# Two-layer block with three attention branches and convolution over prompt and samples

A Trainium2 kernel in raw Bass, and a series of changes to it. Each change is traced through the code, then its result is given.

The kernel runs two layers over 256 prompt tokens and 32 sample tokens held feature-major in `xT`, with five engine programs that order themselves only by named semaphores. `sp` streams weight chunks into `raw`; `act` and `dve` split them into high and low parts `w_hi` and `w_lo`, and `pe` sums products of these parts into PSUM banks, three per `k` in `tile`. A `turn` loop runs the attention branches and the convolution, after which two group norms, the `w_out` product and an output norm close the layer. `Counts` computes every wait value: `take` waits for the next count, `give` increments, `skip` passes over counts that another engine consumes, and `per` holds the counts per loop trip, learned in a first build and used in a second.

## The inputs

The reference program's inputs, by name, type and shape:

~~~text
x_prompt: float32 [1, 256, 2048]
x_sample: float32 [8, 4, 2048]
cache_kv: float32 [2, 20, 128, 4, 2, 128]
cache_win: float32 [2, 8, 256, 2, 2, 128]
state_conv: float32 [2, 8, 2, 1024]
page_table: int32 [8, 2]
c_prompt: float32 [1, 2048]
c_sample: float32 [8, 2048]
w_ada: float32 [2, 2048, 6144]
b_ada: float32 [2, 6144]
g_pre: float32 [2, 2048]
w_in: float32 [2, 2048, 7704]
conv_w: float32 [2, 3, 1024]
cmp_pe: float32 [2, 2, 32, 128]
cmp_w1: float32 [2, 2, 4096, 128]
cmp_w2: float32 [2, 2, 128, 128]
g_grp: float32 [2, 2048]
w_out: float32 [2, 2048, 2048]
g_post: float32 [2, 2048]
~~~

## The kernel

This version passes the check below. Parts that the changes do not touch are left out, as marked.

~~~python
from contextlib import ExitStack
import concourse.bass as bass
from concourse import mybir
import numpy as np
F32 = mybir.dt.float32
F32R = mybir.dt.float32r
ALU = mybir.AluOpType
ACT = mybir.ActivationFunctionType
AX_X = mybir.AxisListType.X
P = 128
DEPTH, DM, SEQ, NB, TS = 2, 2048, 256, 8, 4
KT = DM // P
NTS = NB * TS
T = SEQ + NTS
PAST, PAGE = 256, 128
NC_CONV, NH, NKV, HD = 1024, 8, 2, 128
GQA = NH // NKV
N_IN = 4 * NC_CONV + NH * HD + 6 * NKV * HD + 3 * NH + NH * HD
COL_Q, COL_KV = 4 * NC_CONV, 4 * NC_CONV + NH * HD
COL_G = COL_KV + 6 * NKV * HD
COL_Z = COL_G + 3 * NH
NG = 3 * NH
CMP_LEN, STRIDE, NBLK = 32, 16, 15
NSEQ = NB * NKV
ROWS = 1 + NB
EPS, NEG = 1e-6, -1e30
SCALE = float(HD) ** -0.5
CH = 2 * P
N_SELECT, SEL_BLOCK, WINDOW = 8, 64, 512
assert max(-(-SEQ // SEL_BLOCK), N_SELECT) == N_SELECT == max(-(-(PAST + TS) // SEL_BLOCK), N_SELECT)
assert WINDOW > PAST + TS and (NBLK * STRIDE + CMP_LEN - 1) > PAST + TS - 1
C_ID, C_COS, C_SIN, C_TRI = 0, P, P + T, P + 2 * T
C_CMP = C_TRI + P
C_NEW = C_CMP + 2 * NBLK
C_GM = C_NEW + 4 * NTS
C_SUM = C_GM + NG
C_END = C_SUM + ROWS
def shape_constants():
    c = np.zeros((P, C_END), np.float32)
    c[:, C_ID:C_ID + P] = np.eye(P)
    half = HD // 2
    inv = np.power(np.float32(10000.0), -np.arange(half, dtype=np.float32) / np.float32(half))
    pos = np.concatenate([np.arange(SEQ), np.tile(PAST + np.arange(TS), NB)]).astype(np.float32)
    ang = (pos[None, :] * inv[:, None]).astype(np.float32)
    c[:, C_COS:C_COS + T] = np.concatenate([np.cos(ang), np.cos(ang)])
    c[:, C_SIN:C_SIN + T] = np.concatenate([np.sin(ang), -np.sin(ang)])
    r = np.arange(P)
    c[:, C_TRI:C_TRI + P] = np.where(r[None, :] <= r[:, None], 0.0, NEG)
    for i in range(2):
        ends = np.arange(NBLK) * STRIDE + CMP_LEN - 1
        c[:, C_CMP + i * NBLK:C_CMP + (i + 1) * NBLK] = np.where(ends[None, :] <= r[:, None] + i * P, 0.0, NEG)
    for p in range(4):
        for q in range(NTS):
            b, t = q // TS, q % TS
            ok = (b == 2 * p + r // 64) & (t <= r % TS)
            c[:, C_NEW + p * NTS + q] = np.where(ok, 0.0, NEG)
    for col in range(NG):
        head = col // 3
        c[:, C_GM + col] = (head == ((r // 32) % 2) * GQA + (r % 32) // TS) & (r % 32 < GQA * TS)
    for i in range(2 * ROWS):
        c[i, C_SUM + i % ROWS] = 1.0
    return c
class Counts:
    def __init__(self, eng, sems, per):
        self.eng, self.sems, self.per = eng, sems, per
        self.n = {}
        self.loops = []
    def value(self, name):
        v = self.n.get(name, 0)
        for loop, i in self.loops:
            k = self.per.get((name, loop), 0)
            if k:
                v = i * k + v
        return v
    def take(self, name, k=1):
        self.n[name] = self.n.get(name, 0) + k
        return self.sems[name], self.value(name)
    def give(self, name, k=1):
        self.n[name] = self.n.get(name, 0) + k
        return self.sems[name], k
    def same(self, name):
        return self.sems[name], self.value(name)
    def ahead(self, name, k=1):
        return self.sems[name], self.value(name) + k
    def skip(self, name, k=1):
        self.n[name] = self.n.get(name, 0) + k
    def enter(self, loop, i):
        self.loops.append((loop, i))
        return dict(self.n)
    def leave(self, loop, before, trips):
        self.loops.pop()
        for name in self.n:
            d = self.n[name] - before.get(name, 0)
            known = self.per.setdefault((name, loop), d)
            assert known == d, (name, loop, known, d)
            self.n[name] = before.get(name, 0) + trips * d
PROMPT = {s: (s // 3, s % 3) for s in range(12)}
SAMPLE = {0: (0, 0), 2: (0, 1), 4: (0, 2), 7: (1, 0), 9: (1, 1), 11: (1, 2)}
KTURN = {s: pk for s, pk in SAMPLE.items() if pk[1] < 2}
VTURN = {s: pk for s, pk in SAMPLE.items() if pk[1] == 2}
GATE = (1, 2, 0)
SEMS = """apart a_done act_step av_ready b_done bank0 bank1 c_done c_in c_tanh cache0 cache1 cache2 cache3 cache_used cmp_a
cmp_h cmp_put cmp_tanh const_in dve_step fin_put gate_ready graw h_hi h_ready h_s hi_ready kc_got kc_put
kv_done lo_ready mem_set misc_got misc_put mod_row op_got op_put os_got os_put pool_step pt_got pt_put pts_got
pts_put qc_ready qs_ready raw0 raw1 sp_e sp_nm sp_p sp_put sq_free ss_e ss_nm ss_p ss_put ssq_ready stored
stored2 tile_done tp_got tp_put u_put v_ready v_turn vec_in x_back x_in x_put x_spill x_tile xn y_done y_f
y_hi y_hl y_sq ya_ready yb_ready z_t""".split()
def program(nc, per, ins, outs, consts, spill):
    (x_prompt, x_sample, cache_kv, cache_win, state_conv, page_table, c_prompt, c_sample, w_ada, b_ada, g_pre,
     w_in, conv_w, cmp_pe, cmp_w1, cmp_w2, g_grp, w_out, g_post) = ins
    y_p, y_s, kv_p, kv_s, win_p, win_s, conv_p, conv_s = outs
    with ExitStack() as ctx:
        def sb(name, shape, dt=F32):
            return ctx.enter_context(nc.sbuf_tensor(name, shape, dt))
        raw = sb("raw", [P, 2, KT * CH])
        w_hi = sb("w_hi", [P, 2, KT, P], F32R)
        w_lo = sb("w_lo", [P, 2, KT, P], F32R)
        xT = sb("xT", [P, KT * T])
        h_hi = sb("h_hi", [P, KT, T], F32R)
        h_lo = sb("h_lo", [P, KT, T], F32R)
# ... lines 121 to 128 left out
        X = sb("X", [P, 5, 2 * PAGE])
# ... lines 130 to 159 left out
        rawv = [raw[:, s, :].rearrange("p (k n) -> p k n", k=KT) for s in range(2)]
        w1v = [raw[:, s, :].rearrange("p (j n) -> p j n", j=CMP_LEN) for s in range(2)]
        vtmp = vq[:, 0:2 * T].rearrange("p (s t) -> p s t", s=2)
        vcur = vq[:, 0:512].rearrange("p (b i d) -> p b i d", b=2, i=2)
        qc = vq[:, 512:1024].rearrange("p (s t) -> p s t", s=2)
        kwork = X[:, 0:4, :]
        ident = cst[:, C_ID:C_ID + P]
        tri = cst[:, C_TRI:C_TRI + P]
        eps = small[:, 15:16]
        xsrow = X[0:2 * NB, 0:4, :].rearrange("p a b -> p (a b)")
        uorow = X[0:2 + 2 * NB, 0:4, :].rearrange("p a b -> p (a b)")
        ps = [ctx.enter_context(nc.psum_tensor(f"ps{i}", [P, 512], F32)) for i in range(8)]
        proj = [ps[0], ps[1]]
        pmisc, ptr, pS, pSs, pPT, pO = ps[2], ps[3], ps[4], ps[5], ps[6], ps[7]
        pOs = pmisc
        sems = {n: ctx.enter_context(nc.semaphore(n)) for n in SEMS}
        block = ctx.enter_context(nc.Block())
        def apart(eng):
            eng.sem_inc(sems["apart"], 1)
        class Loop:
            def __init__(self, eng, c, name, trips):
                self.eng, self.c, self.name, self.trips = eng, c, name, trips
            def __enter__(self):
                apart(self.eng)
                self.f = self.eng.Fori(0, self.trips)
                i = self.f.__enter__()
                self.before = self.c.enter(self.name, i)
                return i
            def __exit__(self, *a):
                if a[0]:
                    return False
                self.c.leave(self.name, self.before, self.trips)
                return self.f.__exit__(*a)
        @block.sync
        def _(sp):
            c = Counts(sp, sems, per.setdefault("sp", {}))
            sp.dma_start(cst[:, :], consts).then_inc(*c.give("const_in", 16))
            for i in range(2):
                sp.dma_start(raw[:, 0, i * DM:(i + 1) * DM], x_prompt[0, i * P:(i + 1) * P, :]).then_inc(*c.give("x_in", 16))
            sp.dma_start(raw[0:NTS, 1, 0:DM], x_sample.rearrange("b t d -> (b t) d")).then_inc(*c.give("x_in", 16))
            sp.dma_start(raw[0:1, 1, DM:2 * DM], c_prompt).then_inc(*c.give("c_in", 16))
            sp.dma_start(raw[1:ROWS, 1, DM:2 * DM], c_sample).then_inc(*c.give("c_in", 16))
            sp.dma_start(pages[:, :], page_table.rearrange("b (o g) -> o (b g)", o=1)).then_inc(*c.give("const_in", 16))
            sp.wait_ge(*c.same("const_in"))
            def chunk(slot, src):
                sp.wait_ge(*c.take("lo_ready", 2))
                sp.dma_start(raw[:, slot, :], src).then_inc(*c.give(f"raw{slot}", 16))
            def wcols(w, l, col):
                return w[bass.ds(l, 1), :, bass.ds(col, CH)].rearrange("l (k p) n -> p (l k) n", p=P)
            def load_cache(l, b, slot, kind):
                for pg in range(2):
                    if kind == "win":
                        src = cache_win[bass.ds(l, 1), bass.ds(b, 1), pg * PAGE:(pg + 1) * PAGE].rearrange(
                            "l b t c g d -> (l b t) (c g d)")
                    else:
                        apart(sp)
                        page = sp.value_load(pages[0:1, bass.ds(b * 2 + pg, 1)], min_val=0, max_val=cache_kv.shape[1] - 1)
                        lo = 0 if kind == "cmp" else 2
                        src = cache_kv[bass.ds(l, 1), bass.ds(page, 1), :, lo:lo + 2].rearrange(
                            "l n t c g d -> (l n t) (c g d)")
                    sp.dma_start(ring[:, slot, pg, :], src).then_inc(*c.give(f"cache{slot}", 16))
            with Loop(sp, c, "layer", DEPTH) as l:
# ... lines 222 to 234 left out
                sp.wait_ge(*c.take("ssq_ready"))
                sp.dma_start(spill, xT[:, :]).then_inc(*c.give("x_spill", 16))
                with Loop(sp, c, "ada2", 4) as i:
                    for s in range(2):
# ... lines 239 to 249 left out
                for s in range(2):
                    sp.wait_ge(*c.take("lo_ready", 2))
                    for j in range(0, CMP_LEN, CMP_LEN // 4):
                        sp.dma_start(w1v[s][:, j:j + CMP_LEN // 4, :], cmp_w1[bass.ds(l, 1), s, j * P:(j + CMP_LEN // 4) * P].rearrange(
                            "l (j d) n -> d (l j) n", d=P)).then_inc(*c.give(f"raw{s}", 16))
                for b in range(4, 8):
                    if b % 2 == 0:
                        sp.wait_ge(*c.take("cache_used"))
                    load_cache(l, b, b - 4, "cmp")
                c.skip("lo_ready")
                with Loop(sp, c, "turn", 2) as g:
                    for m in range(2):
                        for kind, off in enumerate((1, 2, 3, 0)):
                            s = kind % 2
                            chunk(s, wcols(w_in, l, off * NC_CONV + g * 512 + m * CH))
                            if kind < 2:
                                for bb in range(2):
                                    if bb == 0:
                                        sp.wait_ge(*c.take("cache_used"))
                                    load_cache(l, g * 4 + m * 2 + bb, 2 * kind + bb, ("slc", "win")[kind])
                for i in range(2):
                    for s in range(2):
                        chunk(s, wcols(w_in, l, COL_Z + (2 * i + s) * CH))
                sp.wait_ge(*c.take("cache_used", 2))
                sp.dma_start(xT[:, :], spill).then_inc(*c.give("x_back", 16))
                with Loop(sp, c, "out", 4) as i:
                    for s in range(2):
                        chunk(s, wcols(w_out, l, i * 512 + s * CH))
        @block.tensor
        def _(pe):
# ... lines 280 to 282 left out
            pe.wait_ge(*c.take("x_in", 48))
            pe.wait_ge(*c.take("mem_set"))
            for k in range(KT):
                b = k % 2
# ... lines 287 to 289 left out
                tr(proj[b][:, SEQ:T], raw[0:NTS, 1, k * P:(k + 1) * P], ident[0:NTS, 0:NTS]).then_inc(*c.give("x_put"))
            pe.wait_ge(*c.take("misc_got"))
            pe.wait_ge(*c.take("c_done"))
            for k in range(KT):
# ... lines 294 to 296 left out
            def tile(s, width=P):
                pe.wait_ge(*c.take("lo_ready"))
                pe.wait_ge(*c.take(f"bank{s}"))
                out = proj[s][0:width, 0:T]
                for k in range(KT):
                    mm(out, w_hi[:, s, k, 0:width], h_hi[:, k, :], start=(k == 0), stop=False)
                    mm(out, w_hi[:, s, k, 0:width], h_lo[:, k, :], start=False, stop=False)
                    last = mm(out, w_lo[:, s, k, 0:width], h_hi[:, k, :], start=False, stop=(k == KT - 1))
                last.then_inc(*c.give("tile_done"))
            def mod_tile(s):
                pe.wait_ge(*c.take("lo_ready"))
                for k in range(KT):
                    mm(proj[s][0:2 * ROWS, 0:P], cHL[:, k, :], w_hi[:, s, k, :], start=(k == 0), stop=False)
                    last = mm(proj[s][0:2 * ROWS, 0:P], cHL[:, k, :], w_lo[:, s, k, :], start=False, stop=(k == KT - 1))
                last.then_inc(*c.give("tile_done"))
            def mod_turn(j):
                pe.wait_ge(*c.take("mod_row"))
                last = mm(pmisc[:, j * ROWS:(j + 1) * ROWS], mrow[:, j % 2, :], cst[0:2 * ROWS, C_SUM:C_END],
                          start=True, stop=True)
                if j == 3:
                    last.then_inc(*c.give("misc_put"))
            def mod_tiles():
                pe.wait_ge(*c.take("misc_got"))
                for j in range(4):
                    mod_tile(j % 2)
                    if j:
                        mod_turn(j - 1)
                mod_turn(3)
            def sum_squares(ready):
                pe.wait_ge(*c.take(ready))
                pe.wait_ge(*c.take("misc_got"))
                mm(pmisc[:, 0:T], ones[:, :], acc[:, :], start=True, stop=True).then_inc(*c.give("misc_put"))
            def kv_turn(j):
                is_v = (j % 4) // 2
                pe.wait_ge(*c.take("v_ready" if is_v else "kv_done"))
                if j:
                    pe.wait_ge(*c.take("tp_got"))
                src = vtmp[:, j % 2, :] if (j >= 4 and is_v) else kvT[:, (0, 4, 6)[j // 4] + (j % 4), :]
                for i in range(2):
                    tr(ptr[:, i * P:(i + 1) * P], src[:, i * P:(i + 1) * P], ident)
                tr(ptr[0:NTS, SEQ:SEQ + P], src[:, SEQ:T], ident).then_inc(*c.give("tp_put"))
# ... lines 338 to 356 left out
            def pe_before(s, g):
                if s == 0:
                    pe.wait_ge(*c.take("v_turn"))
                    mm(ptr[0:NBLK, 0:P], avc[:, 4 * NBLK:5 * NBLK], w2[:, 1, :], start=True, stop=True).then_inc(
                        *c.give("tp_put"))
                    pe.wait_ge(*c.take("tp_got"))
                if s in KTURN:
                    k_turn(s, 0)
            def k_turn(s, b):
                slot = 2 * (KTURN[s][1]) + b
                pe.wait_ge(*c.take(f"cache{slot}", 32))
                for gg in range(NKV):
                    for pg in range(2):
                        last = tr(ptr[:, (gg * 2 + pg) * P:(gg * 2 + pg + 1) * P], ring[:, slot, pg, gg * P:(gg + 1) * P], ident)
                last.then_inc(*c.give("tp_put"))
# ... lines 372 to 458 left out
            with Loop(pe, c, "layer", DEPTH) as l:
                pe.wait_ge(*c.take("vec_in", 128))
                pe.wait_ge(*c.take("misc_got"))
                tr(pmisc[:, 0:120], stage[0:120, 0, 0:P], ident[0:120, 0:120])
                tr(pmisc[:, 128:192], stage[0:64, 1, 0:P], ident[0:64, 0:64])
# ... lines 464 to 484 left out
                pe.wait_ge(*c.take("gate_ready"))
                pe.wait_ge(*c.take("misc_got"))
                apart(pe)
                for i in range(2):
# ... lines 489 to 505 left out
                c.skip("raw1", 16 * 14)
                pe.wait_ge(*c.take("cmp_a"))
                pe.wait_ge(*c.ahead("cmp_h"))
                mm(pSs[:, 0:(NSEQ + 2) * NBLK], w2[:, 0, :], cact[:, 0, :], start=True, stop=True).then_inc(*c.give("kc_put"))
                pe.wait_ge(*c.take("kc_got"))
                with Loop(pe, c, "turn", 2) as g:
# ... lines 512 to 530 left out
                sum_squares("y_done")
            pe.wait_ge(*c.take("ssq_ready"))
            for k in range(KT):
                b = k % 2
                pe.wait_ge(*c.take(f"bank{b}"))
                for i in range(2):
                    tr(proj[b][:, i * P:(i + 1) * P], xv[:, k, i * P:(i + 1) * P], ident)
                tr(proj[b][0:NTS, SEQ:SEQ + P], xv[:, k, SEQ:T], ident).then_inc(*c.give("fin_put"))
        @block.scalar
        def _(act):
            c = Counts(act, sems, per.setdefault("act", {}))
            fn = nc.scalar.activation
            def copy(out, in_, scale=1.0):
                return fn(out, in_, ACT.Copy, scale=scale)
            def split(k):
                if k % 2 == 0:
                    act.wait_ge(*c.take(f"raw{k // 2 % 2}", 16))
                copy(w_hi[:, k % 2, :, :], rawv[k // 2 % 2][:, :, (k % 2) * P:(k % 2 + 1) * P]).then_inc(*c.give("hi_ready"))
            def rstd(n=DM):
                act.wait_ge(*c.take("misc_put"))
                fn(rs[:, :], pmisc[:, 0:T], ACT.Sqrt, scale=1.0 / n, bias=eps).then_inc(*c.give("misc_got"))
            act.wait_ge(*c.take("c_in", 32))
            fn(mixf[0:ROWS, 0:DM], raw[0:ROWS, 1, DM:2 * DM], ACT.Tanh, scale=0.5).then_inc(*c.give("c_tanh"))
            act.wait_ge(*c.take("mem_set"))
            act.sem_inc(*c.give("sp_e"))
            c.skip("cmp_h")
            c.skip("misc_put")
            c.skip("misc_got", 2)
            c.skip("bank0", 1 + KT // 2)
            c.skip("bank1", 1 + KT // 2)
            def mod_slots():
                c.skip("misc_put")
                for k in range(4):
                    yield k
                    act.wait_ge(*c.take("tile_done"))
                    copy(mrow[:, k % 2, :], proj[k % 2][0:2 * ROWS, 0:P]).then_inc(*c.give("mod_row"))
                c.skip("misc_got")
            def turn_out(j, l):
                br, is_v, gg = j // 4, j % 4 // 2, j % 2
                keep = is_v and br
                dst = vtok[:, br - 1, :, :] if keep else stage[:, :, :]
                if not gg and j:
                    act.wait_ge(*c.same("stored"))
                act.wait_ge(*c.take("tp_put"))
                copy(dst[:, 0:2, gg * P:(gg + 1) * P], ptr[:, 0:SEQ].rearrange("p (i d) -> p i d", i=2)).then_inc(*c.give("act_step"))
                copy(dst[0:NTS, 2, gg * P:(gg + 1) * P], ptr[0:NTS, SEQ:SEQ + P]).then_inc(*c.give("tp_got"))
                if gg:
                    act.wait_ge(*c.same("act_step"))
                    act.wait_ge(*c.same("tp_got"))
                    o_p, o_s, n = (kv_p, kv_s, br * 2 + is_v) if br < 2 else (win_p, win_s, is_v)
# ... lines 581 to 588 left out
            with Loop(act, c, "layer", DEPTH) as l:
# ... lines 590 to 596 left out
                with Loop(act, c, "ada2", 4) as i:
                    for k in mod_slots():
                        split((k + 1) % 4)
                        if k == 0:
                            act.wait_ge(*c.take("xn"))
                            for kk in range(4):
                                t = i * 4 + kk
                                fn(mix[:, bass.ds(t, 1), 0:SEQ].rearrange("p a t -> p (a t)"),
                                   mix[:, bass.ds(t, 1), 0:SEQ].rearrange("p a t -> p (a t)"), ACT.Identity,
                                   scale=mod[:, bass.ds(t + 16, 1), 0], bias=mod[:, bass.ds(t, 1), 0]).then_inc(*c.give("act_step"))
                            act.wait_ge(*c.same("act_step"))
                            act.wait_ge(*c.take("h_s"))
                            copy(h_hi[:, bass.ds(i * 4, 4), :], mix[:, bass.ds(i * 4, 4), :]).then_inc(*c.give("h_hi"))
# ... lines 610 to 630 left out
                act.wait_ge(*c.take("tile_done"))
                fn(cbuf[0:NG, 0, :], proj[0][0:NG, 0:T], ACT.Tanh, scale=0.5).then_inc(*c.give("bank0"))
                turn_out(11, l)
                c.skip("misc_put")
                c.skip("misc_got")
                first = True
                for rr in range(4):
                    for i in range(2):
# ... lines 639 to 644 left out
                        act.wait_ge(*c.take("cmp_h"))
                        fn(gz[:, 0, 0:4 * NBLK], cbuf[:, 1, 0:4 * NBLK], ACT.Tanh, scale=0.5).then_inc(*c.give("cmp_tanh"))
                c.skip("cmp_put", 3)
                c.skip("raw0", 64)
                c.skip("raw1", 64)
                for i in range(2):
                    act.wait_ge(*c.take("cmp_h"))
                    fn(gz[:, 0, 0:2 * NBLK], cbuf[:, 1, 0:2 * NBLK], ACT.Tanh, scale=0.5).then_inc(*c.give("cmp_tanh"))
                split(0)
                with Loop(act, c, "turn", 2) as g:
                    for s in range(16):
                        if s == 0:
                            act.wait_ge(*c.take("tp_put"))
                            copy(vcp[:, :], ptr[0:NBLK, 0:P], scale=0.5).then_inc(*c.give("tp_got"))
                        if s in KTURN:
                            act.wait_ge(*c.take("tp_put"))
# ... lines 661 to 668 left out
                        if kind == 2:
                            fn(gz[:, ti, :], proj[ti][:, 0:T], ACT.Tanh, scale=0.5).then_inc(*c.give("z_t"))
                        if s in PROMPT:
                            knd = PROMPT[s][1]
                            act.wait_ge(*c.take("sp_nm"))
                            for i in range(2):
                                w = (slice(0, P), slice(P, 3 * P))[i] if knd < 2 else slice(i * NBLK, (i + 1) * NBLK)
                                fn(prob[:, s % 2, w], pS[:, w], ACT.Exp, scale=SCALE, bias=small[:, i:i + 1],
                                   accum_out=small[:, 2 + i:3 + i]).then_inc(*c.give(("act_step", "sp_e")[i]))
                        if s - 1 in PROMPT:
                            act.wait_ge(*c.take("pt_put"))
# ... lines 680 to 683 left out
                            copy(kwork[:, 2:4, :], ptr[:, :].rearrange("p (g t) -> p g t", g=2)).then_inc(*c.give("tp_got"))
                        if s in VTURN:
                            act.wait_ge(*c.take("tp_put"))
                            copy(vcs[:, :, :], ptr[0:NBLK, :].rearrange("p (q d) -> p q d", q=4), scale=0.5).then_inc(*c.give("tp_got"))
                        if s - 1 in SAMPLE:
                            w = T if SAMPLE[s - 1][1] < 2 else NBLK
                            act.wait_ge(*c.take("ss_nm"))
                            fn(sprob[:, 0:w], pSs[:, 0:w], ACT.Exp, scale=SCALE, bias=small[:, 4:5],
                               accum_out=small[:, 5:6]).then_inc(*c.give("ss_e"))
                        if s - 2 in SAMPLE:
                            act.wait_ge(*c.take("pts_put"))
                            if SAMPLE[s - 2][1] < 2:
                                copy(sprobT[:, 0:SEQ], pSs[:, 0:SEQ]).then_inc(*c.give("act_step"))
                                copy(sprobT[0:NTS, SEQ:3 * P], pSs[0:NTS, SEQ:3 * P]).then_inc(*c.give("act_step"))
                                act.wait_ge(*c.same("act_step"))
                                act.sem_inc(*c.give("pts_got"))
                            else:
                                copy(sprobT[0:NBLK, 0:P], pSs[0:NBLK, 0:P]).then_inc(*c.give("pts_got"))
                rstd(NC_CONV)
                with Loop(act, c, "z", 2):
                    for k in range(4):
                        split((k + 1) % 4)
                        act.wait_ge(*c.take("tile_done"))
                        fn(gz[:, k % 2, :], proj[k % 2][:, 0:T], ACT.Tanh, scale=0.5).then_inc(*c.give("z_t"))
                        c.skip(f"bank{k % 2}")
                for half in range(2):
                    act.wait_ge(*c.take("tp_put"))
                    copy(uorow[:, half * 512:(half + 1) * 512], ptr[0:2 + 2 * NB, :]).then_inc(*c.give("tp_got"))
                act.wait_ge(*c.same("tp_got"))
                act.dma_start(conv_p[bass.ds(l, 1), 0].rearrange("l i n -> (l i) n"), uorow[0:2, :]).then_inc(*c.give("stored", 16))
                act.dma_start(conv_s[bass.ds(l, 1)].rearrange("l b i n -> (l b i) n"), uorow[2:2 + 2 * NB, :]).then_inc(
                    *c.give("stored", 16))
                rstd(NC_CONV)
                act.wait_ge(*c.same("stored"))
                for i in range(4):
                    act.wait_ge(*c.take("y_f"))
                    copy(h_hi[:, 4 * i:4 * i + 4, :], mix[:, 4 * i:4 * i + 4, :]).then_inc(*c.give("y_hi"))
                def out_slot(k, t, ahead):
                    if ahead:
                        split((k + 1) % 4)
                    act.wait_ge(*c.take("tile_done"))
                    act.wait_ge(*c.take("sq_free"))
                    fn(gz[:, k % 2, :], proj[k % 2][:, 0:T], ACT.Square).then_inc(*c.give("y_sq"))
                    copy(mix[:, t, :], proj[k % 2][:, 0:T].unsqueeze(1)).then_inc(*c.give(f"bank{k % 2}"))
                with Loop(act, c, "out", 3) as i:
                    for k in range(4):
                        out_slot(k, bass.ds(i * 4 + k, 1), True)
                for k in range(4):
                    out_slot(k, slice(12 + k, 13 + k), k < 3)
                rstd()
            for k in range(KT):
                b = k % 2
                act.wait_ge(*c.take("fin_put"))
                copy(raw[:, 0, :].rearrange("p (i n) -> p i n", i=2)[:, :, k * P:(k + 1) * P],
                     proj[b][:, 0:SEQ].rearrange("p (i n) -> p i n", i=2)).then_inc(*c.give("act_step"))
                copy(raw[0:NTS, 1, k * P:(k + 1) * P], proj[b][0:NTS, SEQ:SEQ + P]).then_inc(*c.give(f"bank{b}"))
            act.wait_ge(*c.same("act_step"))
            act.wait_ge(*c.same("bank0"))
            act.wait_ge(*c.same("bank1"))
            for i in range(2):
                act.dma_start(y_p[0, i * P:(i + 1) * P, :], raw[:, 0, i * DM:(i + 1) * DM]).then_inc(*c.give("stored", 16))
            act.dma_start(y_s.rearrange("b t d -> (b t) d"), raw[0:NTS, 1, 0:DM]).then_inc(*c.give("stored", 16))
            act.wait_ge(*c.same("stored"))
        @block.vector
        def _(dve):
            c = Counts(dve, sems, per.setdefault("dve", {}))
            tt, ts, stt, cp = nc.vector.tensor_tensor, nc.vector.tensor_scalar, nc.vector.scalar_tensor_tensor, nc.vector.tensor_copy
            def link(ins):
                ins.then_inc(*c.give("dve_step"))
                dve.wait_ge(*c.same("dve_step"))
            nc.vector.memset(ones[:, :], 1.0).then_inc(*c.give("bank0"))
            nc.vector.memset(X[:, 4, :], 0.0).then_inc(*c.give("bank1"))
            nc.vector.memset(eps, EPS).then_inc(*c.give("misc_got"))
            nc.vector.memset(qs[:, :, :], 0.0).then_inc(*c.give("cmp_h"))
            nc.vector.memset(small[:, 0:15], 0.0).then_inc(*c.give("mem_set"))
            for k in range(KT):
                dve.wait_ge(*c.take("x_put"))
                cp(xv[:, k, :], proj[k % 2][:, 0:T]).then_inc(*c.give(f"bank{k % 2}"))
            dve.wait_ge(*c.take("c_tanh"))
            stt(mixf[0:ROWS, 0:DM], mixf[0:ROWS, 0:DM], 1.0, raw[0:ROWS, 1, DM:2 * DM], ALU.add, ALU.mult).then_inc(*c.give("c_done"))
            dve.wait_ge(*c.take("misc_put"))
            cF = gz[:, 0, 0:KT * ROWS].rearrange("p (k r) -> p k r", k=KT)
            ts(cF, pmisc[:, 0:KT * ROWS].rearrange("p (k r) -> p k r", k=KT), 0.5, None, ALU.mult).then_inc(*c.give("misc_got"))
            dve.wait_ge(*c.same("misc_got"))
            link(cp(cHL[:, :, 0:ROWS], cF))
            tt(cHL[:, :, ROWS:2 * ROWS], cF, cHL[:, :, 0:ROWS].bitcast(F32), ALU.subtract).then_inc(*c.give("x_tile", KT))
            dve.wait_ge(*c.same("x_tile"))
            dve.sem_inc(*c.give("lo_ready", 4))
            dve.sem_inc(*c.give("op_got"))
            dve.sem_inc(*c.give("os_got"))
            c.skip("sp_e")
            def split(k, src=None):
                s, r = k % 2, rawv[k // 2 % 2][:, :, (k % 2) * P:(k % 2 + 1) * P]
                dve.wait_ge(*c.take("hi_ready"))
                tt(w_lo[:, s, :, :], r, w_hi[:, s, :, :].bitcast(F32), ALU.subtract).then_inc(*c.give("lo_ready"))
            def mod_slots(i, base):
                for k in range(4):
                    yield k
                    dve.wait_ge(*c.take("tile_done"))
                dve.wait_ge(*c.take("misc_put"))
                j = i * 4 + base
                tt(mod[:, bass.ds(j, 4), :], pmisc[:, 0:4 * ROWS].rearrange("p (k r) -> p k r", k=4),
                   vec[:, bass.ds(j, 4)].unsqueeze(2).to_broadcast([P, 4, ROWS]), ALU.add).then_inc(*c.give("misc_got"))
            def invert_rs():
                dve.wait_ge(*c.take("misc_got"))
                link(nc.vector.reciprocal(rs[:, :], rs[:, :]))
            def rope(src, dst):
                half = HD // 2
                t = ubuf[:, 0, 0:T]
                tt(t[half:P], src[0:half], cst[0:half, C_SIN:C_SIN + T], ALU.mult).then_inc(*c.give("dve_step"))
                tt(t[0:half], src[half:P], cst[half:P, C_SIN:C_SIN + T], ALU.mult).then_inc(*c.give("dve_step"))
                link(tt(dst, src, cst[:, C_COS:C_COS + T], ALU.mult))
                return tt(dst, dst, t, ALU.add)
            def one(ap):
                return ap.rearrange("p a t -> p (a t)")
            samp = lambda ap: ap.rearrange("p k (b t) -> p k b t", t=TS)
            def low(i):
                dve.wait_ge(*c.take("y_hi"))
                tt(h_lo[:, 4 * i:4 * i + 4, :], mix[:, 4 * i:4 * i + 4, :], h_hi[:, 4 * i:4 * i + 4, :].bitcast(F32),
                   ALU.subtract).then_inc(*c.give("y_hl"))
# ... lines 804 to 839 left out
            with Loop(dve, c, "layer", DEPTH) as l:
                dve.wait_ge(*c.take("misc_put"))
                link(cp(vec[:, :], pmisc[:, 0:120]))
                link(cp(X[:, 4, 0:64], pmisc[:, 128:192]))
                cp(stT[:, :, :], pmisc[:, 192:320].rearrange("p (k r) -> p k r", k=8)).then_inc(*c.give("misc_got"))
                split(0)
                with Loop(dve, c, "ada1", 8) as i:
                    for k in mod_slots(i, 0):
                        split((k + 1) % 4)
                dve.wait_ge(*c.same("misc_got"))
                c.skip("misc_put")
                link(stt(mod[:, 16:32, :], mod[:, 16:32, :], 1.0, vec[:, 48:64].unsqueeze(2).to_broadcast([P, 16, ROWS]),
                         ALU.add, ALU.mult))
                invert_rs()
                with Loop(dve, c, "ada2", 4) as i:
                    for k in mod_slots(i, 32):
# ... lines 856 to 865 left out
                        if k == 1:
                            dve.wait_ge(*c.take("h_hi"))
                            tt(h_lo[:, bass.ds(i * 4, 4), :], mix[:, bass.ds(i * 4, 4), :],
                               h_hi[:, bass.ds(i * 4, 4), :].bitcast(F32), ALU.subtract).then_inc(*c.give("h_ready"))
                dve.wait_ge(*c.same("misc_got"))
                link(tt(mod[:, 32:48, :], mod[:, 32:48, :], vec[:, 80:96].unsqueeze(2).to_broadcast([P, 16, ROWS]), ALU.mult))
                with Loop(dve, c, "q", 2) as i:
# ... lines 873 to 877 left out
                for j in range(12):
                    if j < 11:
                        split((j + 1) % 4)
                    else:
                        dve.wait_ge(*c.take("hi_ready"))
                        tt(w_lo[:, 0, :, 0:NG], graw, w_hi[:, 0, :, 0:NG].bitcast(F32), ALU.subtract).then_inc(*c.give("lo_ready"))
                    dve.wait_ge(*c.take("tile_done"))
                    if j % 4 < 2:
# ... lines 886 to 906 left out
                def hidden(i, n, dst, bias=False):
                    dve.wait_ge(*c.take("cmp_put"))
                    if bias:
                        link(cp(small[:, 12 + i:13 + i], pSs[:, 4 * NBLK + 2 * i:4 * NBLK + 2 * i + 1]))
                    ts(cbuf[:, 1, 0:n], pSs[:, 0:n], small[:, 12 + i:13 + i], None, ALU.add).then_inc(*c.give("cmp_h"))
                    dve.wait_ge(*c.take("cmp_tanh"))
                    link(stt(dst, gz[:, 0, 0:n], 1.0, cbuf[:, 1, 0:n], ALU.add, ALU.mult))
# ... lines 914 to 1013 left out
                def out_slot(k, ahead):
                    if ahead:
                        split((k + 1) % 4)
                    dve.wait_ge(*c.take("tile_done"))
                    c.skip(f"bank{k % 2}")
# ... lines 1019 to 1037 left out
        def _(pool):
            c = Counts(pool, sems, per.setdefault("pool", {}))
            tt, cp = nc.gpsimd.tensor_tensor, nc.gpsimd.tensor_copy
            def link(ins):
                ins.then_inc(*c.give("pool_step"))
                pool.wait_ge(*c.same("pool_step"))
            def square(src, done=None):
                link(tt(sqp[:, :], src, src, ALU.mult))
                last = tt(acc[:, :], acc[:, :], sqp[:, :], ALU.add)
                if done:
                    last.then_inc(*c.give(done))
                    pool.wait_ge(*c.same(done))
                else:
                    link(last)
            def one(ap):
                return ap.rearrange("p a t -> p (a t)")
            for l in range(DEPTH):
# ... lines 1055 to 1057 left out
            def squares_of_x():
                with Loop(pool, c, "xsq", 3) as i:
                    pool.wait_ge(*c.take("x_tile", 4))
                    for k in range(4):
                        square(one(xv[:, bass.ds(i * 4 + k, 1), :]))
                pool.wait_ge(*c.take("x_tile", 4))
                for k in range(12, 16):
                    square(xv[:, k, :], "ssq_ready" if k == 15 else None)
            link(nc.gpsimd.memset(sqp[:, :], 0.0))
            pool.wait_ge(*c.ahead("x_tile", KT))
            nc.gpsimd.memset(acc[:, :], 0.0).then_inc(*c.give("sq_free", 2))
            pool.wait_ge(*c.same("sq_free"))
            c.skip("misc_got", 2)
            squares_of_x()
            with Loop(pool, c, "layer", DEPTH) as l:
                c.skip("misc_got", 9)
                pool.wait_ge(*c.take("misc_got"))
                apart(pool)
                link(nc.gpsimd.memset(acc[:, :], 0.0))
                c.skip("misc_got", 5)
                pool.wait_ge(*c.take("kc_got"))
                with Loop(pool, c, "turn", 2) as g:
# ... lines 1080 to 1082 left out
                    def pass_copies(pp):
                        for q in range(4):
                            cp(qs[:, q, 0:16].rearrange("p (r t) -> p r t", r=4),
                               mix[:, 8 + (q % 2) * 4:12 + (q % 2) * 4, bass.ds(g * 16 + (SEQ + 8 * pp + 4 * (q // 2)), TS)]).then_inc(
                                   *c.give("pool_step" if q < 3 else "qs_ready"))
                        cp(avc[:, 5 * NBLK:9 * NBLK], kcT[:, bass.ds(g * (8 * NBLK) + pp * 4 * NBLK, 4 * NBLK)]).then_inc(
                            *c.give("pool_step"))
                        cp(avc[:, 0:4 * NBLK], cact[:, 1, bass.ds(g * (8 * NBLK) + pp * 4 * NBLK, 4 * NBLK)]).then_inc(*c.give("av_ready"))
                    def query(h):
                        cp(qc[:, h % 2, :], one(mix[:, bass.ds(g * 4 + (8 + h), 1), 0:SEQ])).then_inc(*c.give("qc_ready"))
# ... lines 1093 to 1107 left out
                apart(pool)
                nc.gpsimd.memset(sqp[:, :], 0.0).then_inc(*c.give("a_done"))
                pool.wait_ge(*c.same("a_done"))
                pool.wait_ge(*c.take("misc_got"))
                apart(pool)
                link(nc.gpsimd.memset(acc[:, :], 0.0))
# ... lines 1114 to 1117 left out
                apart(pool)
                nc.gpsimd.memset(sqp[:, :], 0.0).then_inc(*c.give("b_done"))
                pool.wait_ge(*c.same("b_done"))
                pool.wait_ge(*c.take("misc_got"))
                apart(pool)
                link(nc.gpsimd.memset(acc[:, :], 0.0))
                with Loop(pool, c, "out", 4):
                    for k in range(4):
                        pool.wait_ge(*c.take("y_sq"))
                        tt(acc[:, :], acc[:, :], gz[:, k % 2, :], ALU.add).then_inc(*c.give("sq_free"))
                        pool.wait_ge(*c.same("sq_free"))
                apart(pool)
                nc.gpsimd.memset(sqp[:, :], 0.0).then_inc(*c.give("y_done"))
                pool.wait_ge(*c.same("y_done"))
                pool.wait_ge(*c.take("misc_got"))
                apart(pool)
                link(nc.gpsimd.memset(acc[:, :], 0.0))
                squares_of_x()
            pool.wait_ge(*c.same("stored2"))
_INS = ["x_prompt", "x_sample", "cache_kv", "cache_win", "state_conv", "page_table", "c_prompt", "c_sample", "w_ada",
        "b_ada", "g_pre", "w_in", "conv_w", "cmp_pe", "cmp_w1", "cmp_w2", "g_grp", "w_out", "g_post"]
_OUTS = [(1, SEQ, DM), (NB, TS, DM), (DEPTH, 1, SEQ, 4, NKV, HD), (DEPTH, NB, TS, 4, NKV, HD), (DEPTH, 1, SEQ, 2, NKV, HD),
         (DEPTH, NB, SEQ, 2, NKV, HD), (DEPTH, 1, 2, NC_CONV), (DEPTH, NB, 2, NC_CONV)]
def kernel(**inputs):
    import concourse.bacc as bacc
    from concourse.bass_utils import run_bass_kernel_spmd as run
    arrays = {f"in_{n}": np.ascontiguousarray(inputs[n]) for n in _INS}
    arrays["in_shape_constants"] = shape_constants()
    per = {}
    for final in (False, True):
        nc = bacc.Bacc("TRN2", target_bir_lowering=False, num_devices=1)
        ins = [nc.dram_tensor(n, a.shape, mybir.dt.from_np(a.dtype), kind="ExternalInput").ap() for n, a in arrays.items()]
        outs = [nc.dram_tensor(f"out_{i}", s, F32, kind="ExternalOutput").ap() for i, s in enumerate(_OUTS)]
        spill = nc.dram_tensor("x_scratch", (P, KT * T), F32, kind="Internal").ap()
        program(nc, per, ins[:-1], outs, ins[-1], spill)
        per_layer = {}
        for counts in per.values():
            for (name, loop), k in counts.items():
                if loop == "layer":
                    assert per_layer.setdefault(name, k) == k, (name, per_layer[name], k)
    r = run(nc, [arrays], core_ids=[0])
    return tuple(r.results[0][f"out_{i}"] for i in range(len(_OUTS)))
~~~

## The check

Each version is built for the chip and then run in the instruction-level simulator with its race detector on. The run must end, and the outputs must be finite and agree with the reference within bounds. A version can fail by a data race (a PSUM bank conflict among them), a semaphore race, a deadlock, NaN or inf, wrong values, a read of memory that it has not written, or a refusal by the build. The simulator fills memory that was never written with NaN and refuses most reads of bytes that still belong to an earlier tile.

## Change 1, to the kernel above

~~~diff
--- before.py
+++ after.py
@@ -175,7 +175,7 @@
         sems = {n: ctx.enter_context(nc.semaphore(n)) for n in SEMS}
         block = ctx.enter_context(nc.Block())
         def apart(eng):
-            eng.sem_inc(sems["apart"], 1)
+            eng.wait_ge(sems["mem_set"], 1)
         class Loop:
             def __init__(self, eng, c, name, trips):
                 self.eng, self.c, self.name, self.trips = eng, c, name, trips
~~~

The change makes `apart` wait for `mem_set` to be at least 1, where it incremented the `apart` semaphore before. Two things are to be checked: whether `mem_set` reaches 1 on `dve` without needing any engine that stops in `apart` to go on first, and whether a wait in that place still separates the instructions on either side of each `apart` call as the increment did.

On `dve` the first five instructions are memsets of `ones`, `X[:, 4, :]`, `eps`, `qs` and `small[:, 0:15]`, and no `dve.wait_ge` stands before them. The fifth carries `c.give("mem_set")`. The first `apart` on `dve` comes with its `layer` loop, behind all five. The memsets need nothing from `sp`, `pe`, `act` or `pool`, so `mem_set` goes from 0 to 1 whichever engine is stopped, and no printed line lowers it. Every wait for 1 is met and stays met.

The old increment raised a semaphore that no printed line waits for, so no engine loses a count. `wait_ge` puts a semaphore instruction at the same position of the same engine's stream. The order of data around it rests on lines that stay. On `pool`, the memset of `acc` still follows `pool.wait_ge(*c.take("misc_got"))` and is closed by `link`. On `sp`, `value_load` of `pages` still follows `sp.wait_ge(*c.same("const_in"))`, which asks for 32 from two DMAs. A met wait adds order and removes none.

Verdict: it passes the check.

Result: the version passed the check.

## Change 2, on top of change 1

~~~diff
--- before.py
+++ after.py
@@ -546,9 +546,9 @@
                 if k % 2 == 0:
                     act.wait_ge(*c.take(f"raw{k // 2 % 2}", 16))
                 copy(w_hi[:, k % 2, :, :], rawv[k // 2 % 2][:, :, (k % 2) * P:(k % 2 + 1) * P]).then_inc(*c.give("hi_ready"))
-            def rstd(n=DM):
+            def rstd():
                 act.wait_ge(*c.take("misc_put"))
-                fn(rs[:, :], pmisc[:, 0:T], ACT.Sqrt, scale=1.0 / n, bias=eps).then_inc(*c.give("misc_got"))
+                fn(rs[:, :], pmisc[:, 0:T], ACT.Sqrt, scale=1.0 / DM, bias=eps).then_inc(*c.give("misc_got"))
             act.wait_ge(*c.take("c_in", 32))
             fn(mixf[0:ROWS, 0:DM], raw[0:ROWS, 1, DM:2 * DM], ACT.Tanh, scale=0.5).then_inc(*c.give("c_tanh"))
             act.wait_ge(*c.take("mem_set"))
@@ -699,7 +699,7 @@
                                 act.sem_inc(*c.give("pts_got"))
                             else:
                                 copy(sprobT[0:NBLK, 0:P], pSs[0:NBLK, 0:P]).then_inc(*c.give("pts_got"))
-                rstd(NC_CONV)
+                rstd()
                 with Loop(act, c, "z", 2):
                     for k in range(4):
                         split((k + 1) % 4)
@@ -713,7 +713,7 @@
                 act.dma_start(conv_p[bass.ds(l, 1), 0].rearrange("l i n -> (l i) n"), uorow[0:2, :]).then_inc(*c.give("stored", 16))
                 act.dma_start(conv_s[bass.ds(l, 1)].rearrange("l b i n -> (l b i) n"), uorow[2:2 + 2 * NB, :]).then_inc(
                     *c.give("stored", 16))
-                rstd(NC_CONV)
+                rstd()
                 act.wait_ge(*c.same("stored"))
                 for i in range(4):
                     act.wait_ge(*c.take("y_f"))
@@ -1138,22 +1138,27 @@
         "b_ada", "g_pre", "w_in", "conv_w", "cmp_pe", "cmp_w1", "cmp_w2", "g_grp", "w_out", "g_post"]
 _OUTS = [(1, SEQ, DM), (NB, TS, DM), (DEPTH, 1, SEQ, 4, NKV, HD), (DEPTH, NB, TS, 4, NKV, HD), (DEPTH, 1, SEQ, 2, NKV, HD),
          (DEPTH, NB, SEQ, 2, NKV, HD), (DEPTH, 1, 2, NC_CONV), (DEPTH, NB, 2, NC_CONV)]
+def build(per, shapes):
+    import concourse.bacc as bacc
+    nc = bacc.Bacc("TRN2", target_bir_lowering=False, num_devices=1)
+    ins = [nc.dram_tensor(f"in_{n}", shape, dt, kind="ExternalInput").ap() for n, shape, dt in shapes]
+    consts = nc.dram_tensor("in_shape_constants", (P, C_END), F32, kind="ExternalInput").ap()
+    outs = [nc.dram_tensor(f"out_{i}", s, F32, kind="ExternalOutput").ap() for i, s in enumerate(_OUTS)]
+    spill = nc.dram_tensor("x_scratch", (P, KT * T), F32, kind="Internal").ap()
+    program(nc, per, ins, outs, consts, spill)
+    return nc
 def kernel(**inputs):
-    import concourse.bacc as bacc
     from concourse.bass_utils import run_bass_kernel_spmd as run
     arrays = {f"in_{n}": np.ascontiguousarray(inputs[n]) for n in _INS}
+    shapes = [(n, arrays[f"in_{n}"].shape, mybir.dt.from_np(arrays[f"in_{n}"].dtype)) for n in _INS]
     arrays["in_shape_constants"] = shape_constants()
     per = {}
-    for final in (False, True):
-        nc = bacc.Bacc("TRN2", target_bir_lowering=False, num_devices=1)
-        ins = [nc.dram_tensor(n, a.shape, mybir.dt.from_np(a.dtype), kind="ExternalInput").ap() for n, a in arrays.items()]
-        outs = [nc.dram_tensor(f"out_{i}", s, F32, kind="ExternalOutput").ap() for i, s in enumerate(_OUTS)]
-        spill = nc.dram_tensor("x_scratch", (P, KT * T), F32, kind="Internal").ap()
-        program(nc, per, ins[:-1], outs, ins[-1], spill)
-        per_layer = {}
-        for counts in per.values():
-            for (name, loop), k in counts.items():
-                if loop == "layer":
-                    assert per_layer.setdefault(name, k) == k, (name, per_layer[name], k)
+    build(per, shapes)
+    per_layer = {}
+    for counts in per.values():
+        for (name, loop), k in counts.items():
+            if loop == "layer":
+                assert per_layer.setdefault(name, k) == k, (name, per_layer[name], k)
+    nc = build(per, shapes)
     r = run(nc, [arrays], core_ids=[0])
     return tuple(r.results[0][f"out_{i}"] for i in range(len(_OUTS)))
~~~

The change drops the argument of `rstd`, so that both calls with `NC_CONV` now scale by `1.0 / DM`, and moves construction of the program into `build`, called twice. Two things are to be checked: whether the factor this puts on both group norms is cancelled by the later `rstd()` over the projected output, and whether the second `build` finds in `per` the counts it needs.

`NC_CONV` is 1024 and `DM` is 2048, so for a sum of squares S each group gets sqrt(S/2048 + eps) in place of sqrt(S/1024 + eps). After the reciprocal both groups are √2 larger. The `w_out` product sums 16 `k` tiles linearly, so `proj` is √2 larger too. `out_slot` squares that same `proj` into `gz` and copies it to `mix`; the last `rstd()` takes the root of the doubled sum, and the √2 divides out. What remains is `EPS` = 1e-6 counting as 2e-6 in a group's mean square and 5e-7 in the output's, which moves a row by 1% only where its mean square is under 5e-5. Projections of a normalised stream, with weights that keep them near order one, lie far above that.

Each engine's `Counts` holds a dictionary inside `per`. In the first `build`, `leave` stores the count per trip with `setdefault`. The second `build` gets the same `per`, so `value` finds each k for `v = i * k + v`, and `leave` asserts that it is unchanged. `run` receives the `nc` of this second `build`, whose inputs are the 19 names of `_INS` and `in_shape_constants`.

Verdict: it passes the check.

Result: the version passed the check.

## Change 3, on top of change 2

~~~diff
--- before.py
+++ after.py
@@ -175,7 +175,7 @@
         sems = {n: ctx.enter_context(nc.semaphore(n)) for n in SEMS}
         block = ctx.enter_context(nc.Block())
         def apart(eng):
-            eng.wait_ge(sems["mem_set"], 1)
+            eng.sem_inc(sems["apart"], 1)
         class Loop:
             def __init__(self, eng, c, name, trips):
                 self.eng, self.c, self.name, self.trips = eng, c, name, trips
@@ -552,7 +552,6 @@
             act.wait_ge(*c.take("c_in", 32))
             fn(mixf[0:ROWS, 0:DM], raw[0:ROWS, 1, DM:2 * DM], ACT.Tanh, scale=0.5).then_inc(*c.give("c_tanh"))
             act.wait_ge(*c.take("mem_set"))
-            act.sem_inc(*c.give("sp_e"))
             c.skip("cmp_h")
             c.skip("misc_put")
             c.skip("misc_got", 2)
@@ -769,9 +768,6 @@
             tt(cHL[:, :, ROWS:2 * ROWS], cF, cHL[:, :, 0:ROWS].bitcast(F32), ALU.subtract).then_inc(*c.give("x_tile", KT))
             dve.wait_ge(*c.same("x_tile"))
             dve.sem_inc(*c.give("lo_ready", 4))
-            dve.sem_inc(*c.give("op_got"))
-            dve.sem_inc(*c.give("os_got"))
-            c.skip("sp_e")
             def split(k, src=None):
                 s, r = k % 2, rawv[k // 2 % 2][:, :, (k % 2) * P:(k % 2 + 1) * P]
                 dve.wait_ge(*c.take("hi_ready"))
~~~

The change turns `apart` back into an increment and removes the start-up increments of `sp_e`, `op_got` and `os_got`, with the `c.skip("sp_e")` on `dve`. Two things are to be checked: whether the first waits of `pe` on `sp_e`, `op_got` and `os_got` can be met without these increments, and whether `act` and `dve` still count `sp_e` alike.

`pS` is the single bank `ps[4]`, and the prompt's `Exp` on `act` reads its scores there. A count of `sp_e` tells `pe` that the bank has been read and may take the next scores. `act` gives one per slot of `PROMPT`, on the half with `i` = 1, so 12 per turn. Before the first scores no `Exp` has run; the count for that first wait came from `act.sem_inc(*c.give("sp_e"))`, which is gone.

The circle closes as follows. `pe` needs `sp_e` at 1 and it is 0. The remaining giver is the `Exp`, which stands behind `act.wait_ge(*c.take("sp_nm"))`. `sp_nm` announces the bias `small[:, i:i + 1]`, which `dve` forms from the scores in `pS`. Those scores are the ones `pe` has not written. All three engines wait for good.

`act` and `dve` do count alike, both from 0. The missing `op_got` and `os_got` are a second fault, reached later, since `pO` and `pOs` take probabilities that no `Exp` has made yet.

Verdict: it deadlocks.

Result: the version deadlocked.

~~~text
DeadlockException: Deadlock detected!
simulate(): machine quiescent with 10 timeline(s) still parked — deadlock:
  Core 0: ACT waits for DVE, DVE waits for PE, PE waits for ACT.
  The program has branches, so an instruction said to be still to come may never run.
  Core 0: ACT is stuck at I-5873 (Activation, kernel.py:675): sp_nm (Sem150) is 0 and must be >= 1. DVE I-7265 (TensorScalarPtr, kernel.py:967) would add 1, but comes 7 instructions after I-7244, where DVE is stuck; 11 more instructions would add to it.
  Core 0: DVE is stuck at I-7244 (TensorTensor, kernel.py:963): sp_put (Sem152) is 0 and must be >= 1. PE I-3256 (Matmult, kernel.py:392) would add 1, but comes 2 instructions after I-9984, where PE is stuck; 11 more instructions would add to it.
[cut]
~~~

## Change 4, to the kernel above

~~~diff
--- before.py
+++ after.py
@@ -713,7 +713,7 @@
                 act.dma_start(conv_p[bass.ds(l, 1), 0].rearrange("l i n -> (l i) n"), uorow[0:2, :]).then_inc(*c.give("stored", 16))
                 act.dma_start(conv_s[bass.ds(l, 1)].rearrange("l b i n -> (l b i) n"), uorow[2:2 + 2 * NB, :]).then_inc(
                     *c.give("stored", 16))
-                rstd(NC_CONV)
+                rstd()
                 act.wait_ge(*c.same("stored"))
                 for i in range(4):
                     act.wait_ge(*c.take("y_f"))
~~~

The change calls `rstd()` in place of `rstd(NC_CONV)` after the `conv_p` and `conv_s` stores, and leaves the call before the `z` loop with `NC_CONV`. Two things are to be checked: whether `rs` there has the divisor that its sum of squares in `pmisc` calls for, and whether the two groups enter the `w_out` product with the relative scale that the reference gives them.

`ones` is 1.0 throughout, so `mm(pmisc[:, 0:T], ones[:, :], acc[:, :], start=True, stop=True)` sums `acc` over 128 partitions. `pool` gives `a_done`, waits for `misc_got`, clears `acc`, and only later gives `b_done`, so the two norms have separate sums. Each covers 1024 channels: `NC_CONV` and `NH * HD` are both 1024. The changed call serves the second sum and divides it by `DM` = 2048. `rs` comes out smaller by √2, and after the reciprocal the second group is 1.414 times too large.

The call before the `z` loop keeps 1024, so the first group A has its right scale. `pe` sums 16 `k` tiles across both groups, and `proj` holds A + 1.414 B where the reference has A + B. The last `rstd()` divides all 2048 outputs of a token by one number, so it sets their length and cannot mend the ratio. For unrelated parts of equal power the cosine is 2.414/2.449 = 0.986, an error of 17% in the branch. The second layer then computes its keys, values and convolution from a wrong input.

Verdict: it gives wrong values.

Result: the version gave wrong values.

~~~text
output 0 (1, 256, 2048): relative error 1.241e-01 (under 2e-2 is asked for); farthest at (0, 208, 757): 2.759575605392456 for 1.1887824535369873
output 1 (8, 4, 2048): relative error 1.237e-01 (under 2e-2 is asked for); farthest at (6, 3, 868): -0.38999223709106445 for 1.2042574882507324
output 2 (2, 1, 256, 4, 2, 128): relative error 5.291e-02 (under 2e-2 is asked for); farthest at (1, 0, 4, 2, 1, 86): 1.0941842794418335 for 0.6377899646759033
output 3 (2, 8, 4, 4, 2, 128): relative error 5.413e-02 (under 2e-2 is asked for); farthest at (1, 0, 1, 0, 0, 19): 0.44036394357681274 for 0.8797019720077515
output 4 (2, 1, 256, 2, 2, 128): relative error 5.284e-02 (under 2e-2 is asked for); farthest at (1, 0, 162, 1, 0, 47): 0.4825892746448517 for 0.012510061264038086
[cut]
~~~

## Change 5, to the kernel above

~~~diff
--- before.py
+++ after.py
@@ -699,7 +699,7 @@
                                 act.sem_inc(*c.give("pts_got"))
                             else:
                                 copy(sprobT[0:NBLK, 0:P], pSs[0:NBLK, 0:P]).then_inc(*c.give("pts_got"))
-                rstd(NC_CONV)
+                rstd()
                 with Loop(act, c, "z", 2):
                     for k in range(4):
                         split((k + 1) % 4)
~~~

The change calls `rstd()` in place of `rstd(NC_CONV)` before the `z` loop, and leaves the call after the `conv_p` and `conv_s` stores with `NC_CONV`. Two things are to be checked: whether the two groups keep the relative scale of the reference when `w_out` sums over them, and whether the later `rstd()` over the output removes whatever factor the new divisor brings.

The rows of `w_out` number 2048, taken as 16 `k` tiles of 128, and they hold two groups of 1024 channels, `NC_CONV` and `NH * HD`. The call before the `z` loop serves the sum that `pool` closes with `a_done`; the one after the stores serves `b_done`, and `acc` is cleared between them. The first now divides a sum over 1024 channels by 2048, so its `rs` is √2 too small and group A comes out 1.414 times too large. The second keeps 1024 and B is right. `pe` adds both in one accumulation, and `proj` holds 1.414 A + B where the reference has A + B.

`out_slot` squares `proj` into `gz` and copies it to `mix`, and `rstd()` yields one divisor per token for all 2048 outputs. Dividing by it removes a factor common to A and B, and here there is none. With unrelated parts of equal power the direction has cosine 0.986 to the right one, which is a 17% error of the branch, far above rounding. The wrong stream feeds the second layer as well.

Verdict: it gives wrong values.

Result: the version gave wrong values.

~~~text
output 0 (1, 256, 2048): relative error 1.255e-01 (under 2e-2 is asked for); farthest at (0, 208, 757): -0.4570784568786621 for 1.1887824535369873
output 1 (8, 4, 2048): relative error 1.255e-01 (under 2e-2 is asked for); farthest at (0, 3, 1528): -2.2217752933502197 for -3.7133290767669678
output 2 (2, 1, 256, 4, 2, 128): relative error 5.284e-02 (under 2e-2 is asked for); farthest at (1, 0, 4, 2, 1, 86): 0.18598076701164246 for 0.6377899646759033
output 3 (2, 8, 4, 4, 2, 128): relative error 5.419e-02 (under 2e-2 is asked for); farthest at (1, 0, 1, 0, 0, 19): 1.308398723602295 for 0.8797019720077515
output 4 (2, 1, 256, 2, 2, 128): relative error 5.284e-02 (under 2e-2 is asked for); farthest at (1, 0, 162, 1, 0, 47): -0.44497013092041016 for 0.012510061264038086
[cut]
~~~

## Change 6, on top of change 1

~~~diff
--- before.py
+++ after.py
@@ -99,7 +99,7 @@
 KTURN = {s: pk for s, pk in SAMPLE.items() if pk[1] < 2}
 VTURN = {s: pk for s, pk in SAMPLE.items() if pk[1] == 2}
 GATE = (1, 2, 0)
-SEMS = """apart a_done act_step av_ready b_done bank0 bank1 c_done c_in c_tanh cache0 cache1 cache2 cache3 cache_used cmp_a
+SEMS = """a_done act_step av_ready b_done bank0 bank1 c_done c_in c_tanh cache0 cache1 cache2 cache3 cache_used cmp_a
 cmp_h cmp_put cmp_tanh const_in dve_step fin_put gate_ready graw h_hi h_ready h_s hi_ready kc_got kc_put
 kv_done lo_ready mem_set misc_got misc_put mod_row op_got op_put os_got os_put pool_step pt_got pt_put pts_got
 pts_put qc_ready qs_ready raw0 raw1 sp_e sp_nm sp_p sp_put sq_free ss_e ss_nm ss_p ss_put ssq_ready stored
@@ -546,13 +546,12 @@
                 if k % 2 == 0:
                     act.wait_ge(*c.take(f"raw{k // 2 % 2}", 16))
                 copy(w_hi[:, k % 2, :, :], rawv[k // 2 % 2][:, :, (k % 2) * P:(k % 2 + 1) * P]).then_inc(*c.give("hi_ready"))
-            def rstd(n=DM):
+            def rstd():
                 act.wait_ge(*c.take("misc_put"))
-                fn(rs[:, :], pmisc[:, 0:T], ACT.Sqrt, scale=1.0 / n, bias=eps).then_inc(*c.give("misc_got"))
+                fn(rs[:, :], pmisc[:, 0:T], ACT.Sqrt, scale=1.0 / DM, bias=eps).then_inc(*c.give("misc_got"))
             act.wait_ge(*c.take("c_in", 32))
             fn(mixf[0:ROWS, 0:DM], raw[0:ROWS, 1, DM:2 * DM], ACT.Tanh, scale=0.5).then_inc(*c.give("c_tanh"))
             act.wait_ge(*c.take("mem_set"))
-            act.sem_inc(*c.give("sp_e"))
             c.skip("cmp_h")
             c.skip("misc_put")
             c.skip("misc_got", 2)
@@ -699,7 +698,7 @@
                                 act.sem_inc(*c.give("pts_got"))
                             else:
                                 copy(sprobT[0:NBLK, 0:P], pSs[0:NBLK, 0:P]).then_inc(*c.give("pts_got"))
-                rstd(NC_CONV)
+                rstd()
                 with Loop(act, c, "z", 2):
                     for k in range(4):
                         split((k + 1) % 4)
@@ -713,7 +712,7 @@
                 act.dma_start(conv_p[bass.ds(l, 1), 0].rearrange("l i n -> (l i) n"), uorow[0:2, :]).then_inc(*c.give("stored", 16))
                 act.dma_start(conv_s[bass.ds(l, 1)].rearrange("l b i n -> (l b i) n"), uorow[2:2 + 2 * NB, :]).then_inc(
                     *c.give("stored", 16))
-                rstd(NC_CONV)
+                rstd()
                 act.wait_ge(*c.same("stored"))
                 for i in range(4):
                     act.wait_ge(*c.take("y_f"))
~~~

The change removes `apart` from `SEMS`, drops the start-up `sp_e` increment on `act`, and makes every `rstd` scale by `1.0 / DM`. Two things are to be checked: whether the `sp_e` values that `pe` and `dve` wait for, the latter after `c.skip("sp_e")`, are still reached, and whether the factor on both group norms is cancelled by the norm after `w_out`.

In the version it starts from, `apart` waits on `mem_set`, so no printed line uses the name taken from `SEMS`. `sp_e` now has one kind of giver on `act`, the `Exp` with `i` = 1 of each `PROMPT` slot. That `Exp` reads `pS`, the single bank `ps[4]`, and its count lets `pe` put new scores there. The count for the first scores, ahead of any `Exp`, was the start-up one, now removed.

So `pe` waits for `sp_e` at 1 with the value at 0. The first `Exp` would give it, but `act` stands at `act.wait_ge(*c.take("sp_nm"))`. `dve` gives `sp_nm` once it has the row maximum of the scores in `pS`, and `pe` has not written them. `pe` waits for `act`, `act` for `dve`, `dve` for `pe`. The `c.skip("sp_e")` left on `dve` is a second fault: its first wait asks for 2, but it comes after the scores, so `pe` stops first.

The divisor does no harm: a √2 on both groups passes linearly through `w_out` and leaves with the last `rstd()`.

Verdict: it deadlocks.

Result: the version deadlocked.

~~~text
DeadlockException: Deadlock detected!
simulate(): machine quiescent with 10 timeline(s) still parked — deadlock:
  Core 0: ACT waits for DVE, DVE waits for PE, PE waits for ACT.
  The program has branches, so an instruction said to be still to come may never run.
  Core 0: ACT is stuck at I-5873 (Activation, kernel.py:675): sp_nm (Sem149) is 0 and must be >= 1. DVE I-7267 (TensorScalarPtr, kernel.py:970) would add 1, but comes 7 instructions after I-7246, where DVE is stuck; 11 more instructions would add to it.
  Core 0: DVE is stuck at I-7246 (TensorTensor, kernel.py:966): sp_put (Sem151) is 0 and must be >= 1. PE I-3256 (Matmult, kernel.py:392) would add 1, but comes 2 instructions after I-9990, where PE is stuck; 11 more instructions would add to it.
[cut]
~~~

## Change 7, on top of change 2

~~~diff
--- before.py
+++ after.py
@@ -175,7 +175,7 @@
         sems = {n: ctx.enter_context(nc.semaphore(n)) for n in SEMS}
         block = ctx.enter_context(nc.Block())
         def apart(eng):
-            eng.wait_ge(sems["mem_set"], 1)
+            eng.sem_inc(sems["apart"], 1)
         class Loop:
             def __init__(self, eng, c, name, trips):
                 self.eng, self.c, self.name, self.trips = eng, c, name, trips
~~~

The change makes `apart` increment the `apart` semaphore again, where it waited for `mem_set` to be at least 1. Two things are to be checked: whether every engine that uses what `dve` clears at the start is ordered behind those memsets by some other wait, and whether increments of `apart` from several engines, with no wait on it, are free of a semaphore race.

`pe` keeps `pe.wait_ge(*c.take("mem_set"))` ahead of its first transpose, and `act` keeps the same wait ahead of every `Exp` that uses `small`. `mem_set` is given by the fifth memset on `dve`, behind `ones` and `X[:, 4, :]` on a queue that the Trainium skill's page "PSUM — Partial Sum Buffer" calls strict FIFO. The memset of `eps` gives the first count of `misc_got`; `pe` takes it before any product that gives `misc_put`, and `rstd` waits for `misc_put` before it reads `eps`. In the printed lines `pool` writes `qs` only in the `turn` loop, behind its wait for 16 counts of `x_tile`, which `dve` gives after the memsets and 16 copies. No printed line of `sp` touches these buffers.

The semaphore `apart` appears in `SEMS` and in the function `apart`, and no printed line waits for it. Five engines raise it, in whatever order, and no instruction's start depends on the value. A semaphore race between these increments needs a wait whose meaning changes with their order, and here there is none.

Verdict: it passes the check.

Result: the version passed the check.

## Change 8, to the kernel above

~~~diff
--- before.py
+++ after.py
@@ -546,9 +546,9 @@
                 if k % 2 == 0:
                     act.wait_ge(*c.take(f"raw{k // 2 % 2}", 16))
                 copy(w_hi[:, k % 2, :, :], rawv[k // 2 % 2][:, :, (k % 2) * P:(k % 2 + 1) * P]).then_inc(*c.give("hi_ready"))
-            def rstd(n=DM):
+            def rstd():
                 act.wait_ge(*c.take("misc_put"))
-                fn(rs[:, :], pmisc[:, 0:T], ACT.Sqrt, scale=1.0 / n, bias=eps).then_inc(*c.give("misc_got"))
+                fn(rs[:, :], pmisc[:, 0:T], ACT.Sqrt, scale=1.0 / DM, bias=eps).then_inc(*c.give("misc_got"))
             act.wait_ge(*c.take("c_in", 32))
             fn(mixf[0:ROWS, 0:DM], raw[0:ROWS, 1, DM:2 * DM], ACT.Tanh, scale=0.5).then_inc(*c.give("c_tanh"))
             act.wait_ge(*c.take("mem_set"))
@@ -699,7 +699,7 @@
                                 act.sem_inc(*c.give("pts_got"))
                             else:
                                 copy(sprobT[0:NBLK, 0:P], pSs[0:NBLK, 0:P]).then_inc(*c.give("pts_got"))
-                rstd(NC_CONV)
+                rstd()
                 with Loop(act, c, "z", 2):
                     for k in range(4):
                         split((k + 1) % 4)
@@ -713,7 +713,7 @@
                 act.dma_start(conv_p[bass.ds(l, 1), 0].rearrange("l i n -> (l i) n"), uorow[0:2, :]).then_inc(*c.give("stored", 16))
                 act.dma_start(conv_s[bass.ds(l, 1)].rearrange("l b i n -> (l b i) n"), uorow[2:2 + 2 * NB, :]).then_inc(
                     *c.give("stored", 16))
-                rstd(NC_CONV)
+                rstd()
                 act.wait_ge(*c.same("stored"))
                 for i in range(4):
                     act.wait_ge(*c.take("y_f"))
~~~

The change drops the argument of `rstd`, so that both calls that passed `NC_CONV` now scale by `1.0 / DM` like the others. Two things are to be checked: whether the common factor that this puts on the two group norms is cancelled by the `rstd()` over the projected output, and whether `eps` weighs little enough in each of these norms to keep the result within bounds.

`NC_CONV` and `NH * HD` are both 1024, so both group sums cover 1024 channels, and both calls now divide by `DM` = 2048. Each `rs` is √2 smaller and, after the reciprocal, each group √2 larger; their ratio is unchanged. The product over 16 `k` tiles is linear, so `proj` is √2 times the reference's. `out_slot` takes `ACT.Square` of this `proj` into `gz` and copies the same `proj` to `mix`. `pool` sums the squares, which are doubled, and the last `rstd()`, whose divisor was `DM` already, returns a root √2 larger. Dividing `mix` by it cancels the factor.

For `eps`, sqrt(S/2048 + 1e-6) equals sqrt(S/1024 + 2e-6)/√2, so a group norm sees twice the `EPS`. With mean square m that shifts the row by 5e-7/m. In the output norm `EPS` counts as half, a shift of 2.5e-7/q for mean square q. Either reaches 1% only where the mean square is at or below 5e-5. The rows here come from projections of a normalised stream of 2048 channels; with weights that keep them near order one they lie well above that.

Verdict: it passes the check.

Result: the version passed the check.
